# A change to a kernel

A Trainium2 kernel in raw Bass. Each change is traced through the code before it is run; then its result is given, and at the end why.

## The inputs

From the reference program:

~~~python
D_MODEL = 1024
BATCH = 1
SEQ = 512
DEPTH = 1
HG_HEADS = 4
HG_KDIM = 128
HG_VDIM = 128
HG_KWIDTH = HG_HEADS * HG_KDIM
HG_WIDTH = HG_HEADS * HG_VDIM
DA_HEADS = 4
DA_HEAD_DIM = 64
DA_WIDTH = DA_HEADS * 2 * DA_HEAD_DIM
MIX_WIDTH = HG_WIDTH + DA_WIDTH
IN_SIZES = (HG_KWIDTH, HG_KWIDTH, HG_WIDTH, HG_WIDTH, DA_WIDTH, DA_WIDTH, DA_WIDTH)
IN_WIDTH = sum(IN_SIZES)
D_FF = -(-8 * D_MODEL // (3 * 256)) * 256
CHUNK = 64
Q_BLOCK = 128
EPS = 1e-6
N_MOD = 6
HEAD_DIM = 64
NSA_HEADS = 8
NSA_KV_GROUPS = 2
NSA_REP = NSA_HEADS // NSA_KV_GROUPS
SB_HEADS = 8
CMP_BLOCK = 32
CMP_STRIDE = 16
CMP_HIDDEN = 2 * HEAD_DIM
SEL_BLOCK = 64
SEL_TOPK = 8
WINDOW = 512
SEL_Q_CHUNK = 64
D_FF_2 = -(-8 * D_MODEL // (3 * 256)) * 256
RMS_EPS = 1e-6
NEG_INF = -1e30
FORCE_PRIORITY = 1e4
ATTN_SCALE = 1.0 / math.sqrt(HEAD_DIM)
NSA_Q_DIM = NSA_HEADS * HEAD_DIM
NSA_KV_DIM = 6 * NSA_KV_GROUPS * HEAD_DIM
NSA_GATE_DIM = 3 * NSA_HEADS
SB_QKV_DIM = 3 * SB_HEADS * HEAD_DIM
def setup_inputs(seed=0):
    out = dict(first_inputs(seed))
    for name, value in second_inputs(seed + 1).items():
        if name != "x":
            out[name + "_2"] = value
    return out
def setup_inputs(seed=0):
    import zlib
    import numpy as np
    out = dict(_drawn_inputs(seed))
    spreads = {}
    factors = {'b_ada': 4.121,
     'norm1_w': 7.383,
     'hgrn_gnorm_w': 8.0,
     'diff_lambda_q1': 4.001,
     'diff_lambda_k1': 64.0,
     'diff_lambda_q2': 64.0,
     'diff_subln_w': 64.0,
     'norm2_w': 8.0,
     'cmp_pos_k_2': 200.0,
     'cmp_pos_v_2': 23.843,
     'diff_lambda_k2': 8.0}
    for name, (base, spread) in spreads.items():
        noise = np.random.default_rng([zlib.crc32(name.encode()), seed]).standard_normal(out[name].shape)
        drawn = base * np.exp(spread * noise) if base else spread * noise
        out[name] = __import__('jax').numpy.asarray(drawn.astype(out[name].dtype))
    for name, factor in factors.items():
        out[name] = (out[name] * factor).astype(out[name].dtype)
    return out
~~~

## The kernel

This version passes the check below. Parts that the changes do not touch are left out, as marked.

~~~python
from contextlib import ExitStack
import concourse.bass as bass
from concourse import mybir
F32 = mybir.dt.float32
F32R = mybir.dt.float32r
I32 = mybir.dt.int32
ALU = mybir.AluOpType
ACT = mybir.ActivationFunctionType
AX_X = mybir.AxisListType.X
ds = bass.ds
P = 128
T = 512
NT = T // P
D = 1024
KT = D // P
# ... lines 16 to 18 left out
NSA_H, GROUPS, REP, HD = 8, 2, 4, 64
# ... lines 20 to 30 left out
CLAMP, SQ_SCALE, SQ_BACK, SQ_OVER = 2.0 ** 64, 2.0 ** -34, 2.0 ** 68, 2.0 ** 60
B_ADA, NORM_A, NORM_B, NORM_F, LB, GNORM, SUBLN = 0, 48, 56, 64, 72, 80, 81
POS_K, POS_V = 72, 88
U1, H1, Y1 = 0, 1, 1
FRONT, FSLOTS, MSLOTS = 8, 8, 4
# ... lines 36 to 51 left out
def build(nc, t_in, out):
    PH, UNITS = plan()
    ctx = ExitStack()
    with ctx:
        base = 1280
        here = [base]
        def at(name, shape, dt=F32, where=None):
            n = 4
            for s in shape[1:]:
                n *= s
            off = here[0] if where is None else where
            if where is None:
                here[0] += (n + 31) // 32 * 32
            return nc.alloc_sbuf_tensor_at(name, shape, dt, offset=off)
        res = at("res", [P, KT, T])
        u_at = here[0]
        uh = at("uh", [P, KT, T], F32R)
        ul = at("ul", [P, KT, T], F32R)
# ... lines 70 to 76 left out
        ones = at("ones", [P, P])
        vt1 = at("vt1", [P, P])
        vt2 = at("vt2", [P, P])
        mod1 = at("mod1", [P, 48])
        mod2 = at("mod2", [P, 48])
        gain = at("gain", [P, 4, KT])
        lamv = at("lamv", [P, 4, HD])
        tiny = at("tiny", [P, 64])
        n_at = here[0]
        ssq = at("ssq", [P, T])
        sq = at("sq", [P, 2, T])
        rstd = at("rstd", [P, T])
        tn = at("tn", [P, 4, T])
        here[0] += 256
        r_at = here[0]
        K2 = 4 * T
# ... lines 93 to 98 stand in the diff
        fh = [at(f"fh{n}", [P, KT * P], F32R, where=w + 2 * K2) for n, w in enumerate(f_at)]
        p1 = at("p1", [P, 28, T], where=r_at)
        mixh = at("mixh", [P, KT, T], F32R, where=r_at + 28 * K2)
        mixl = at("mixl", [P, KT, T], F32R, where=r_at + 36 * K2)
        h_at = r_at + 28 * K2
# ... lines 104 to 178 left out
        lsc = tiny[:, 10:34]
        rv = tiny[:, 40:44]
        epst = tiny[:, 44:45]
        eps2, rcolr = tiny[:, 38:39], tiny[:, 34:38]
        std, rcol, stdr = tiny[:, 50:54], tiny[:, 54:58], tiny[:, 58:62]
        B = [ctx.enter_context(nc.psum_tensor(f"bank{i}", [P, T], F32)) for i in range(8)]
        def sem(name):
            return ctx.enter_context(nc.semaphore(name))
        x_in, vec_in, lam_in = [sem(f"x_in{j}") for j in range(NT)], sem("vec_in"), sem("lam_in")
# ... lines 188 to 194 stand in the diff
        w_in = [sem("w_in0"), sem("w_in1")]
        w_hi, w_split = sem("w_hi"), sem("w_split")
        unit_done = sem("unit_done")
        drain_a, drain_v = sem("drain_a"), sem("drain_v")
        sq_ok, ssq_ok = sem("sq_ok"), sem("ssq_ok")
        n_sum, n_std, n_col, n_rstd = sem("n_sum"), sem("n_std"), sem("n_col"), sem("n_rstd")
# ... lines 201 to 203 left out
        n_t, n_uh, n_ul = sem("n_t"), sem("n_uh"), sem("n_ul")
# ... lines 205 to 319 left out
        def _(sp):
            def load_unit(ph, i, c):
# ... lines 322 to 324 left out
                sp.wait_ge(w_split, u - 1)
                sp.dma_start(wraw[:, slot, 0:nk * P], src).then_inc(w_in[slot], 16)
            def load_mod(j):
                if j < 16 + MSLOTS:
                    sp.wait_ge(unit_done, FRONT + U1)
                else:
                    sp.wait_ge(mod_done, j - MSLOTS + 1)
                t = j % 48
                sp.dma_start(ada[:, j % MSLOTS, :], ADA[j // 48][t * P:(t + 1) * P, :]).then_inc(ada_in[j % MSLOTS], 16)
# ... lines 334 to 337 left out
            def load_front_mod(q):
                k, tile = q // 2, q // 2 + (0 if q % 2 else KT)
                if q >= FSLOTS:
                    sp.wait_ge(mod_done, q - FSLOTS + 1)
                sp.dma_start(ada0[:, q % FSLOTS, :], ADA[0][tile * P:(tile + 1) * P, :]).then_inc(ada0_in[q % FSLOTS], 16)
            def load_front_unit(n):
# ... lines 344 to 362 stand in the diff
                def body(i):
                    for c in range(ph.units):
                        load_unit(ph, i, c)
                        if isinstance(i, int):
# ... lines 367 to 372 left out
                else:
                    over(sp, name, body, peel=bool(tail))
# ... lines 375 to 384 left out
            def compress_weights():
                sp.wait_ge(n_rstd, 2)
                for n, (w1, w2) in enumerate((("cmp_w1_k_2", "cmp_w2_k_2"), ("cmp_w1_v_2", "cmp_w2_v_2"))):
                    sp.dma_start(w1c[:, n], t_in[w1][0].rearrange("(j p) h -> p j h", p=P)).then_inc(c_in, 16)
                    sp.dma_start(w2c[:, 2 * n, :], t_in[w2][0]).then_inc(c_in, 16)
# ... lines 390 to 402 left out
            for j in (0, 1, 2, 3):
                sp.wait_ge(o_row[j], 2)
                sp.dma_start(out[0, j * P:(j + 1) * P, :], outb[:, j, :]).then_inc(stored, 16)
            sp.wait_ge(stored, 16 * NT)
        @block.gpsimd
        def _(g):
# ... lines 409 to 421 left out
            def add_square(k, t):
                g.wait_ge(sq_ok, KT * (k - 1) + t + 1)
                if t == 1:
                    if k > 1:
                        g.wait_ge(n_sum, k - 1)
                    nc.gpsimd.tensor_tensor(ssq[:], sq[:, 0], sq[:, 1], ALU.add).then_inc(ssq_ok, 1)
                else:
                    g.wait_ge(ssq_ok, 6 * (k - 1) + t - 1)
                    nc.gpsimd.tensor_tensor(ssq[:], ssq[:], sq[:, t % 2], ALU.add).then_inc(ssq_ok, 1)
            def add_raw_square(t):
                g.wait_ge(sqr_ok, t + 1)
                if t == 1:
                    nc.gpsimd.tensor_tensor(ssr[:], sqr[:, 0], sqr[:, 1], ALU.add).then_inc(ssr_ok, 1)
                else:
                    g.wait_ge(ssr_ok, t - 1)
                    nc.gpsimd.tensor_tensor(ssr[:], ssr[:], sqr[:, t % 2], ALU.add).then_inc(ssr_ok, 1)
# ... lines 438 to 440 left out
            g.wait_ge(n_ul, KT)
# ... lines 442 to 455 left out
            g.wait_ge(n_ul, KT * 3)
            g.wait_ge(r_sum, 1)
            g.wait_ge(c_in, 64)
            for n, pos in enumerate((POS_K, POS_V)):
# ... lines 460 to 463 left out
                for level, k in enumerate((8, 4, 2, 1)):
                    g.wait_ge(c_pos, 5 * n + level + 1)
                    dst = wpos[:, 0:k] if k > 1 else wfin[:, n:n + 1]
                    nc.gpsimd.tensor_tensor(dst, wpos[:, 0:k], wpos[:, k:2 * k], ALU.add).then_inc(c_pos, 1)
# ... lines 468 to 493 left out
        def _(pe):
# ... lines 495 to 504 left out
            def passes_both(banks, slots, rh, rl, n_before):
                for k in range(KT):
                    pe.wait_ge(n_ul, n_before + k + 1)
# ... lines 508 to 585 left out
            def norm(k):
                pe.wait_ge(ssq_ok, 6 * k)
                for j in range(NT):
                    nc.tensor.matmul(B[4][:, j:j + 1], ssq[:, j * P:(j + 1) * P], ones[:, 0:1], start=(j == 0),
                                     stop=False, skip_group_check=True)
                pe.wait_ge(sq_ok, KT * k)
                for j in range(NT):
                    mm = nc.tensor.matmul(B[4][:, j:j + 1], sq[:, 1, j * P:(j + 1) * P], ones[:, 0:1], start=False,
                                          stop=(j == NT - 1), skip_group_check=True)
                mm.then_inc(n_sum, 1)
            def spread(bank, column, ready, n, signal):
                pe.wait_ge(ready, n)
                for j in range(NT):
                    mm = nc.tensor.transpose(bank[:, j * P:(j + 1) * P], column[:, j:j + 1].broadcast_to([P, P]),
# ... lines 600 to 609 stand in the diff
                nc.tensor.matmul(B[n][:], a[:, kk], uh[:, k, :], start=(k == 0), stop=False)
                nc.tensor.matmul(B[n][:], a[:, kk], ul[:, k, :], start=False, stop=False)
                mm = nc.tensor.matmul(B[n][:], b[:, kk], uh[:, k, :], start=False, stop=(k == KT - 1))
                if k == KT - 1:
                    mm.then_inc(unit_done, 1)
            for k in range(KT):
                begun = min(2 * k, FRONT)
# ... lines 617 to 623 stand in the diff
                for n in range(min(begun + 2, FRONT)):
                    front_tile(n, k)
            def a1_slot(p):
                ph = PH["a1"]
                for n, k in (divmod(x, KT) for x in range(SLOT_END[p - 1] if p else 0, SLOT_END[p])):
# ... lines 629 to 633 left out
                    nc.tensor.matmul(bank[:], a, uh[:, k, :], start=(k == 0), stop=False)
                    nc.tensor.matmul(bank[:], a, ul[:, k, :], start=False, stop=False)
                    mm = nc.tensor.matmul(bank[:], wl[:, slot, k * P:(k + 1) * P], uh[:, k, :], start=False,
# ... lines 637 to 639 left out
            for h in range(HEADS1):
                q, k, v = p1[:, h, :], p1[:, 4 + h, :], p1[:, 8 + h, :]
                pe.wait_ge(drain_a, max(FRONT, DRAINED[8 + h]))
# ... lines 643 to 793 left out
            out1_first(7)
            ph = PH["out1"]
            for t in range(KT):
                slot = take(ph, 0, t)
                if t < 3:
                    pe.wait_ge(mx_f, HEADS1 + (3, 4, 2)[t])
                passes(OUT1_BANKS[t], slot, NT, mixh, mixl, NT, t < 3, True, (mx_l, NT) if t == 0 else None)
            norm(1)
            spread(B[7], rcol, n_col, 2, n_rstd)
            ffn("ff1", KT, H1)
            down("down1", 0)
            norm(2)
            spread(B[7], rcol, n_col, 3, n_rstd)
            simple("kc2", uh, ul, 2 * KT)
            pe.wait_ge(ssr_ok, 7)
            for j in range(NT):
                mm = nc.tensor.matmul(B[6][:, j:j + 1], ssr[:, j * P:(j + 1) * P], ones[:, 0:1], start=(j == 0),
                                      stop=(j == NT - 1), skip_group_check=True)
            mm.then_inc(r_sum, 1)
            simple("qa2", uh, ul, part=(0, 1))
            spread(B[6], rcolr, r_col, 1, r_rstd)
            pe.wait_ge(c_in, 64)
            pe.wait_ge(drain_a, PH["kc2"].a0 + 2)
            for n in range(2):
                for jj in range(16):
                    nc.tensor.matmul(B[4 + n][:, 0:GROUPS * NCMP].rearrange("p (g n) -> p g n", g=GROUPS),
                                     w1c[:, n, jj, :],
                                     kds[:, n, :, 2 * jj:2 * jj + CSTRIDE * (NCMP - 1) + 1:CSTRIDE],
                                     start=(jj == 0), stop=False, skip_group_check=True)
                pe.wait_ge(c_pos, 5 * n + 5)
                mm = nc.tensor.matmul(B[4 + n][:, CPAD * GROUPS:CPAD * GROUPS + 1], wfin[:, n, :], ones[:, 0:1],
                                      start=False, stop=True, skip_group_check=True)
                mm.then_inc(c_h, 1)
            simple("qa2", uh, ul, part=(1, 2))
# ... lines 828 to 907 left out
            def pair_output(m):
# ... lines 909 to 912 left out
                if first and br == 0:
                    for ab in range(2):
                        r = (2 * pair + ab) % REP
                        nc.tensor.matmul(B[0][64 * ab:64 * ab + 64, :], vc[CPAD * r:CPAD * (r + 1), pair // 2, :],
                                         wct[CPAD * r:CPAD * (r + 1), pair // 2, :], start=True, stop=False,
                                         skip_group_check=True)
# ... lines 919 to 972 left out
            for i in range(ph.iters):
                for c in range(4):
                    slot = take(ph, i, c)
                    if c < 2:
                        pe.wait_ge(drain_a, ph.a0 + max(0, 2 * i + c - 1))
                        passes(B[c], slot, KT, uh, ul, 0, True, True)
                    else:
                        pe.wait_ge(drain_v, ph.d0 + 2 * i + c - 3)
                        passes(B[c], slot, 4, mih, mil, 4 * (c - 2), True, True)
            out_proj("out2", yh, yl, (y_l, 0))
            norm(3)
            spread(B[7], rcol, n_col, 4, n_rstd)
            ffn("ff2", 3 * KT, H1 + FT)
            down("down2", FT, tiles_out=True)
            turn_out(KT - 2)
            norm(4)
            pe.wait_ge(o_last, 1)
            for j in range(NT):
                mm = nc.tensor.transpose(B[5 + j % 2][:, j * P:(j + 1) * P],
# ... lines 992 to 994 left out
        def _(act):
            A = nc.scalar.activation
            def square(k, t, scale=SQ_ROOT):
# ... lines 998 to 1002 left out
                A(sq[:, t % 2], res[:, t, :], ACT.Square, scale=scale).then_inc(sq_ok, 1)
            def raw_square(t):
                if t >= 2:
                    act.wait_ge(ssr_ok, max(t - 2, 1))
                A(sqr[:, t % 2], res[:, t, :], ACT.Square, scale=SQ_ROOT).then_inc(sqr_ok, 1)
            def norm_std(k, bias=epst):
                act.wait_ge(n_sum, k)
                A(std, B[4][:, 0:NT], ACT.Sqrt, bias=bias).then_inc(n_std, 1)
            def norm_u(nu, shift):
                for t in range(KT):
                    act.wait_ge(n_t, KT * (nu - 1) + t + 1)
                    A(uh[:, t, :], tn[:, t % 4], ACT.Identity, bias=shift[:, t:t + 1]).then_inc(n_uh, 1)
# ... lines 1015 to 1029 left out
            def final_squares(k):
                ph = PH["down2"]
                for t in range(KT):
                    act.wait_ge(drain_v, ph.d0 + t + 1)
                    square(k, t)
                    if t < KT - 1:
                        if t >= 2:
                            act.wait_ge(o_t, t - 1)
                        A(resw[:, t % 2], res[:, t, :], ACT.Copy, scale=vt2[:, NORM_F + t:NORM_F + t + 1]).then_inc(o_n, 1)
                    if t:
                        act.wait_ge(o_t, t)
                        A(outb[:, :, (t - 1) * P:t * P], B[2 + (t - 1) % 2][:].rearrange("p (j f) -> p j f", j=NT),
                          ACT.Copy).then_inc(o_c, 1)
            def ffn(name, base):
                ph = PH[name]
                def body(i):
# ... lines 1046 to 1048 left out
                    A(hh[:, ds(i, 1), :].rearrange("p a t -> p (a t)"), hf[:, 0], ACT.Copy).then_inc(hh_ok, 1)
                over(act, name, body)
            act.wait_ge(c_land[0], 16)
            A(scb[:, 0, :], scb[:, 0, :], ACT.Silu).then_inc(c_silu, 1)
            nc.scalar.preload_act_table(ACT.Sqrt)
# ... lines 1054 to 1075 stand in the diff
                A(p1[:, TILES["a1"][n], :], B[(ph.u0 + n) % 2][:], ACT.Copy).then_inc(drain_a, 1)
            def log_decay(h):
                act.wait_ge(g_k, h + 1)
                A(ff[:], ff[:], ACT.Ln).then_inc(g_ln, 1)
            def exp_level(h, lv):
                act.wait_ge(g_x, 9 * h + lv + 1)
                if lv < 7:
                    m = LEVELS[lv]
                    xv = xx[:, lv % 2].rearrange("p (n c) -> p n c", c=2 * m)
                    A(xv[:, :, m:2 * m], xv[:, :, m:2 * m], ACT.Exp)
                    A(xv[:, :, 0:m], xv[:, :, 0:m], ACT.Exp, scale=-1.0).then_inc(g_e, 1)
                else:
                    src, dst = (bb[:], xx[:, 1]) if lv == 7 else (xx[:, 0], xx[:, 0])
                    A(dst, src, ACT.Exp).then_inc(g_e, 1)
# ... lines 1090 to 1092 left out
            for n, tile in enumerate(TILES["in1"]):
# ... lines 1094 to 1097 left out
                A(p1[:, tile, :], B[n][:], ACT.Sigmoid if 4 <= tile < 8 else ACT.Copy).then_inc(drain_a, 1)
                if n == 6:
                    exp_level(0, 0)
            for h in range(HEADS1):
                act.wait_ge(g_turn, 2 * h + 1)
                A(vtm[:], B[3][:], ACT.Copy).then_inc(g_turned, 1)
# ... lines 1104 to 1111 left out
                A(kht[:], B[3][:], ACT.Copy).then_inc(g_turned, 1)
                if h + 1 < HEADS1:
                    exp_level(h + 1, 0)
                else:
# ... lines 1116 to 1119 left out
                    A(scb[:, 1, :], scb[:, 1, :], ACT.Silu).then_inc(c_silu, 1)
                act.wait_ge(g_o, h + 1)
                A(p1[:, 8 + h, :], B[2][:], ACT.Copy)
                for c in range(NT):
                    if h or c:
                        act.wait_ge(ss_ok, 4 * h + c)
                    mm = A(junk[:, 0:P], B[2][:, c * P:(c + 1) * P], ACT.Square,
                           scale=SQ_SCALE, accum_out=ssh[:, 4 * h + c:4 * h + c + 1])
# ... lines 1128 to 1130 left out
            A(rsh[:, 0:16], ssh[:, 0:16], ACT.Sqrt, bias=epst, scale=SQ_BACK / P).then_inc(rs_ok, 1)
# ... lines 1132 to 1139 left out
            def da_taken(m):
# ... lines 1141 to 1144 left out
                A(wt1[m % 2][:, 0:ZLEN[i]], B[2 + m % 2][:, 0:ZLEN[i]], ACT.Copy).then_inc(wt_ok, 1)
# ... lines 1146 to 1151 left out
            for m in range(DA_TILES_N + 3):
                if m - 1 in HG_AT:
                    h = HG_AT[m - 1]
                    act.wait_ge(mx_f, h + 1)
                    A(mixh[:, h, :], p1[:, 12 + h, :], ACT.Copy).then_inc(mx_h, 1)
                if m >= 6 and m % NT == 2:
                    h = m // NT - 1
                    act.wait_ge(pv_ok, 4 * h + 4)
                    A(p1[:, 24 + h, :], B[0][:], ACT.Copy).then_inc(o_kept, 1)
                if m in V_AT:
                    h = V_AT[m]
                    act.wait_ge(v_turn, h + 1)
                    A(vd1[:, h % 2], spare(m)[:], ACT.Copy).then_inc(v_turned, 1)
# ... lines 1165 to 1170 left out
                if m < 12 and m % 2:
                    n = m // 2
                    act.wait_ge(unit_done, PH["da1"].u0 + n + 1 + U1)
                    A(p1[:, TILES["da1"][n], :], B[1][:], ACT.Copy).then_inc(drain_a, 1)
# ... lines 1175 to 1177 left out
            A(rsh[:, 16:32], ssh[:, 16:32], ACT.Sqrt, bias=epst, scale=SQ_BACK / P).then_inc(rs_ok, 1)
            for h in range(HEADS1):
                act.wait_ge(mx_f, HEADS1 + h + 1)
                A(mixh[:, HEADS1 + h, :], p1[:, 16 + h, :], ACT.Copy).then_inc(mx_h, 1)
# ... lines 1182 to 1185 left out
            A(wfs[:], wfs[:], ACT.Sqrt).then_inc(wf_ok, 1)
# ... lines 1187 to 1202 left out
            A(stdr, B[6][:, 0:NT], ACT.Sqrt, bias=epst).then_inc(r_std, 1)
            drain("qa2", qa, 0, ACT.Copy, part=(0, 1))
# ... lines 1205 to 1212 left out
            drain("qa2", qa, 0, ACT.Copy, part=(1, 2))
            act.wait_ge(c_kv, 1)
            A(kc[:], B[2][:, 0:GROUPS * CPAD].rearrange("p (g n) -> p g n", g=GROUPS), ACT.Copy).then_inc(c_kvc, 1)
            A(vc[:], B[3][:, 0:P].rearrange("p (g d) -> p g d", g=GROUPS), ACT.Copy).then_inc(c_kvc, 1)
# ... lines 1217 to 1242 left out
            A(zcf, zcf, ACT.Exp, scale=SCALE).then_inc(c_e, 1)
# ... lines 1244 to 1249 left out
            def fill_drain(m):
# ... lines 1251 to 1255 left out
                if ph.name == "b2":
                    A(qkvb[:, n, :], B[1][:], ACT.Copy).then_inc(drain_a, 1)
                else:
                    A(gs[:, n // 2 + 4 * (n % 2), :], B[1][:], ACT.Sigmoid).then_inc(drain_a, 1)
            def take_pair(m):
                act.wait_ge(a_pv, m + 1)
                A(mih[:, closes(m), :], B[0][:], ACT.Copy).then_inc(mh_ok, 1)
            def pair_taken(m):
# ... lines 1264 to 1266 left out
                for ab in range(2):
                    act.wait_ge(a_t, 2 * m + ab + 1)
                    A(wt2[2 * (m % 2) + ab][:, 0:ZLEN[i]], B[2 + ab][:, 0:ZLEN[i]], ACT.Copy).then_inc(a_wt, 1)
# ... lines 1270 to 1277 left out
            def pair_sigmoids(m):
                i, n = work(m)[2], m - NSA_TILES
                for ab in range(2):
# ... lines 1281 to 1284 left out
                    A(kp[2 * (m % 2) + ab][:, 0:ZLEN[i]], bank, ACT.Sigmoid, scale=-SCALE).then_inc(sb_s, 1)
                    act.wait_ge(a_t, 2 * (m - 3) + ab + 1)
                    A(zt[2 * (m % 3) + ab][:, 0:ZLEN[i]], bank, ACT.Sigmoid, scale=SCALE).then_inc(sb_s, 1)
            for m in range(ATT_TILES + 3):
# ... lines 1289 to 1299 left out
                if m == 0:
                    act.wait_ge(c_t, 1)
                    A(wct[:, 0], B[2][:], ACT.Copy)
                    A(wct[:, 1], B[3][:], ACT.Copy).then_inc(c_wt, 1)
                fill_drain(m)
            act.wait_ge(ml_ok, 8)
            for i in range(KT):
# ... lines 1307 to 1313 left out
                A(yh[:, i, :], yf[:, 0], ACT.Copy).then_inc(y_h, 1)
            nc.scalar.preload_act_table(ACT.Sqrt)
            residual_squares("out2", 3)
            norm_std(3)
            norm_u(3, mod2[:, 24:32])
            ffn("ff2", FT)
            nc.scalar.preload_act_table(ACT.Sqrt)
            final_squares(4)
            norm_std(4)
            act.wait_ge(n_col, 5)
            act.wait_ge(o_c, KT - 1)
            act.wait_ge(o_t, KT)
            for j in (1, 3):
                A(outb[:, j, 0:D - P], outb[:, j, 0:D - P], ACT.Copy, scale=rcol[:, j:j + 1]).then_inc(o_row[j], 1)
                A(outb[:, j, D - P:D], B[5 + j % 2][:, j * P:(j + 1) * P], ACT.Copy, scale=rcol[:, j:j + 1]).then_inc(o_row[j], 1)
        @block.vector
        def _(v):
            V = nc.vector
            seq = [0]
            def split(u, slot, landed=None, nk=KT):
                v.wait_ge(w_in[slot], 16 * (u // 2 + 1 - FRONT // 2) if landed is None else landed)
                if isinstance(u, int) and u < FRONT + 2:
                    v.wait_ge(unit_done, u - FRONT + 1 + U1)
# ... lines 1337 to 1341 left out
                V.tensor_tensor(wl[:, slot, 0:n], wraw[:, slot, 0:n], wh[:, slot, 0:n].bitcast(F32),
                                ALU.subtract).then_inc(w_split, 1)
# ... lines 1344 to 1346 left out
            def ahead(ph, i, c, nk=KT):
                uc = ph.u0 + c + 1
                landed = None if isinstance(i, int) else i * (8 * ph.units) + 16 * (uc // 2 + 1 - FRONT // 2)
                split(i * ph.units + uc, uc % 2, landed, nk)
            def modulation(j):
                m, t, slot = j // 48, j % 48, j % MSLOTS
                modt, vt = (mod1, vt1) if m == 0 else (mod2, vt2)
                v.wait_ge(ada_in[slot], 16 * ((j - 16) // MSLOTS + 1))
                if j == 48:
                    v.wait_ge(c_silu, 2)
                V.tensor_tensor_reduce(ada[:, slot, :], ada[:, slot, :], scb[:, m, :], 1.0, vt[:, t:t + 1],
                                       ALU.mult, ALU.add, modt[:, t:t + 1]).then_inc(mod_done, 1)
            def front_modulation(q):
                t, slot = q // 2 + (0 if q % 2 else KT), q % FSLOTS
                v.wait_ge(ada0_in[slot], 16 * (q // FSLOTS + 1))
                V.tensor_tensor_reduce(ada0[:, slot, :], ada0[:, slot, :], scb[:, 0, :], 1.0, vt1[:, t:t + 1],
                                       ALU.mult, ALU.add, mod1[:, t:t + 1]).then_inc(mod_done, 1)
            def front_rest(n):
                v.wait_ge(w_hi, n + 1)
                raw, hi, lo = ((wraw[:, n, :], wh[:, n, :], wl[:, n, :]) if n < 2
                               else (fraw[n - 2][:], fh[n - 2][:], fl[n - 2][:]))
                V.tensor_tensor(lo, raw, hi.bitcast(F32), ALU.subtract).then_inc(w_split, 1)
# ... lines 1369 to 1382 left out
            def add_residual(name, gates, skip_last=False):
                ph = PH[name]
                per = ph.units // 2
                def body(i, last=False):
                    for t in range(2):
# ... lines 1388 to 1396 left out
                        V.scalar_tensor_tensor(r, B[t][:], gcol, r, op0=ALU.mult, op1=ALU.add).then_inc(drain_v, 1)
# ... lines 1398 to 1407 left out
            def norm_rstd(k):
                v.wait_ge(n_std, k)
                V.reciprocal(rcol, std).then_inc(n_col, 1)
            def norm_u(nu, shift):
                v.wait_ge(gain_ok, nu)
                v.wait_ge(n_rstd, nu)
                for t in range(KT + 1):
                    if t < KT:
                        if KT * nu + t >= 4:
                            v.wait_ge(n_ul, KT * nu + t - 3)
                        V.scalar_tensor_tensor(tn[:, t % 4], res[:, t, :], gain[:, nu, t:t + 1], B[7][:],
                                               op0=ALU.mult, op1=ALU.mult).then_inc(n_t, 1)
                    if t:
                        s = t - 1
                        v.wait_ge(n_uh, KT * nu + s + 1)
                        V.scalar_tensor_tensor(ul[:, s, :], tn[:, s % 4], shift[:, s:s + 1],
                                               uh[:, s, :].bitcast(F32), op0=ALU.add,
                                               op1=ALU.subtract).then_inc(n_ul, 1)
            def gains(nu, modt, vt, norm_row, sc_col):
                V.scalar_tensor_tensor(gain[:, nu, :], modt[:, sc_col:sc_col + 8], 1.0,
                                       vt[:, norm_row:norm_row + 8], op0=ALU.add, op1=ALU.mult).then_inc(gain_ok, 1)
            def ffn(name, base):
                ph = PH[name]
                def body(i, begun=False):
# ... lines 1432 to 1438 left out
                    V.tensor_tensor(hl[:, ds(i, 1), :].rearrange("p a t -> p (a t)"), hf[:, 0],
                                    hh[:, ds(i, 1), :].rearrange("p a t -> p (a t)").bitcast(F32),
                                    ALU.subtract).then_inc(hl_ok, 1)
# ... lines 1442 to 1448 left out
            def link(ins):
                ins.then_inc(setup_v, 1)
                sv[0] += 1
                v.wait_ge(setup_v, sv[0])
# ... lines 1453 to 1466 left out
            def level_masks(levels):
                for lv in levels:
                    m = LEVELS[lv]
                    mlink(V.tensor_scalar(ge, xor, float(m), None, ALU.is_ge))
# ... lines 1471 to 1508 stand in the diff
                    link(V.tensor_tensor(lbs, lsc[:, 4:8], lsc[:, 16:20], ALU.mult))
                    link(V.tensor_scalar(oml, lbs, -1.0, 1.0, ALU.mult, ALU.add))
                    link(V.tensor_tensor(lsc[:, 22:23], lsc[:, 20:21], lsc[:, 21:22], ALU.subtract))
                    link(V.tensor_scalar(nlam, lsc[:, 22:23], LAMBDA_INIT, -1.0, ALU.add, ALU.mult))
            level_masks(range(5, 7))
# ... lines 1514 to 1516 left out
            def forget(h):
                fk = p1[:, 4 + h, :]
                v.wait_ge(drain_a, DRAINED[4 + h])
                V.tensor_scalar(ff[:], fk, oml[:, h:h + 1], lbs[:, h:h + 1], ALU.mult, ALU.add).then_inc(g_f, 1)
                v.wait_ge(g_f, h + 1)
                V.tensor_scalar(fk, ff[:], -1.0, 1.0, ALU.mult, ALU.add).then_inc(g_k, 1)
            def decay_sums(h):
                v.wait_ge(g_ln, h + 1)
                V.tensor_tensor_scan(bb[:], rmask[:], ff[:], 0.0, ALU.mult, ALU.add).then_inc(g_bb, 1)
                v.wait_ge(g_bb, h + 1)
            def exponents(lv):
# ... lines 1528 to 1531 left out
                V.tensor_tensor(xv, bv, ref, ALU.subtract).then_inc(g_x, 1)
# ... lines 1533 to 1537 left out
            for h in range(HEADS1):
# ... lines 1539 to 1582 left out
                V.tensor_tensor(xx[:, 0].rearrange("p (c t) -> p c t", c=NT),
                                bb[:].rearrange("p (c t) -> p c t", c=NT)[:, :, P - 1:P].broadcast_to([P, NT, P]),
                                bb[:].rearrange("p (c t) -> p c t", c=NT), ALU.subtract).then_inc(g_x, 2)
# ... lines 1586 to 1604 left out
                for c in (1, 2):
                    v.wait_ge(g_s, 3 * h + c)
                    V.scalar_tensor_tensor(st[:, c, :], st[:, c - 1, :], xx[:, 1, c * P + P - 1:c * P + P],
                                           B[3][:, c * P:(c + 1) * P], op0=ALU.mult, op1=ALU.add).then_inc(g_s, 1)
# ... lines 1609 to 1631 left out
            def da_weights(m):
# ... lines 1633 to 1639 left out
                V.scalar_tensor_tensor(b, a, r[:, 0:1], b, op0=ALU.mult, op1=ALU.add).then_inc(w_ok, 1)
# ... lines 1641 to 1668 left out
            def mix_rest(h):
                v.wait_ge(mx_h, h + 1)
                V.tensor_tensor(mixl[:, h, :], p1[:, 12 + h, :], mixh[:, h, :].bitcast(F32),
                                ALU.subtract).then_inc(mx_l, 1)
            def add_out1(ph, t, bank):
                v.wait_ge(unit_done, ph.u0 + t + 1 + U1)
                V.scalar_tensor_tensor(res[:, t, :], bank[:], mod1[:, 16 + t:17 + t], res[:, t, :],
                                       op0=ALU.mult, op1=ALU.add).then_inc(drain_v, 1)
# ... lines 1677 to 1761 left out
            V.reciprocal(rcolr, stdr).then_inc(r_col, 1)
# ... lines 1763 to 1770 left out
            for n in range(2):
# ... lines 1772 to 1774 left out
                V.tensor_scalar(hx[:, n], B[4 + n][:, 0:GROUPS * NCMP], hb[:, n:n + 1], None,
                                ALU.add).then_inc(c_hx, 1)
# ... lines 1777 to 1785 left out
            for b in range(2):
                ins = V.tensor_tensor(zc[:, :, b:NSA_H:2, :],
# ... lines 1788 to 1793 left out
            V.tensor_tensor(z3, z3, cmx.unsqueeze(2).broadcast_to([P, 32, CPAD]), ALU.subtract).then_inc(c_v, 1)
# ... lines 1795 to 1811 left out
            def rest_of_pair(pair):
                v.wait_ge(mh_ok, pair + 1)
                V.tensor_tensor(mil[:, pair, :], B[0][:], mih[:, pair, :].bitcast(F32),
                                ALU.subtract).then_inc(ml_ok, 1)
# ... lines 1816 to 1854 left out
            def pair_masked(m):
                i = work(m)[2]
                v.wait_ge(a_z, m + 1)
                for ab in range(2):
                    zd = B[4 + 2 * (m % 2) + ab][:, i * P:(i + 1) * P]
                    V.tensor_tensor(zd, zd, nst[:], ALU.add).then_inc(sb_m, 1)
# ... lines 1861 to 1892 left out
            def y_rest(i):
                v.wait_ge(y_h, i + 1)
                V.tensor_tensor(yl[:, i, :], yf[:, 0], yh[:, i, :].bitcast(F32), ALU.subtract).then_inc(y_l, 1)
            unit_after(PH["mergeA"], 0, 0)
            rest_of_pair(7)
            for i in range(KT):
# ... lines 1899 to 1912 left out
                V.tensor_tensor(yf[:, 0], ms[:, 0], ms[:, 1], ALU.add).then_inc(y_f, 1)
            y_rest(KT - 1)
            gains(3, mod2, vt2, NORM_B, 32)
# ... lines 1916 to 1921 left out
            add_residual("down2", mod2[:, 40:48], skip_last=True)
            k = KT - 1
            v.wait_ge(drain_v, PH["down2"].d0 + KT)
            v.wait_ge(o_t, k - 1)
            V.tensor_scalar(resw[:, k % 2], res[:, k, :], vt2[:, NORM_F + k:NORM_F + k + 1], None,
                            ALU.mult).then_inc(o_last, 1)
            norm_rstd(4)
            v.wait_ge(n_col, 5)
            v.wait_ge(o_t, KT)
            v.wait_ge(o_c, KT - 1)
            for j in (0, 2):
                V.tensor_scalar(outb[:, j, 0:D - P], outb[:, j, 0:D - P], rcol[:, j:j + 1], None,
                                ALU.mult).then_inc(o_row[j], 1)
                V.tensor_scalar(outb[:, j, D - P:D], B[5 + j % 2][:, j * P:(j + 1) * P], rcol[:, j:j + 1], None,
                                ALU.mult).then_inc(o_row[j], 1)
# ... lines 1937 to 1943 left out
def kernel(**inputs):
# ... lines 1945 to 1976 left out
    arrays, t_in = {}, {}
    for name, a in laid.items():
        a = _np.ascontiguousarray(a)
        arrays[f"in_{name}_dram"] = a
        t_in[name] = nc.dram_tensor(f"in_{name}_dram", a.shape, _mybir.dt.from_np(a.dtype), kind="ExternalInput").ap()
# ... lines 1982 to 1985 left out
~~~

## The check

Each version is built for the chip and then run in the instruction-level simulator with its race detector on. The run must end, and the outputs must be finite and agree with the reference within bounds. A version can fail by a data race, a semaphore race, a deadlock, NaN or inf, wrong values, a read of memory that it has not written, or a refusal by the build. The simulator fills memory that was never written with NaN and refuses most reads of bytes that still belong to an earlier tile. The race detector takes semaphore waits and drains, with what follows from them, as order. Queue order serves between TensorE's matmuls and transposes, except in the row-tile case below; on another engine it does not order a compute instruction's write after an earlier compute instruction's read, whatever the distance. It also counts as data races, when nothing orders them, two engines on one PSUM bank and 32-partition quadrant, reads included; two matmuls from different row tiles of one tiling mode into one bank and quadrant; and two Pool instructions in which different Q7 cores both read or both write the same 16 partitions, the cores being counted from each operand's start partition. A wait on an engine's compute instruction covers its earlier compute instructions. Most reads of SBUF or PSUM bytes last written under another tensor's name are refused, padding included.

## Change 1, to the kernel above

~~~diff
--- before.py
+++ after.py
@@ -93,6 +93,7 @@
         s_at = r_at + 44 * K2
         ada0 = at("ada0", [P, FSLOTS, D], where=r_at + 28 * K2)
         sqf = at("sqf", [P, 4, T], where=s_at)
+        xn = at("xn", [P, KT, T], where=r_at)
         f_at = [r_at + (10 + 4 * n) * K2 for n in range(4)] + [a_at, a_at + 4 * K2]
         fraw = [at(f"fraw{n}", [P, KT * P], where=w) for n, w in enumerate(f_at)]
         fl = [at(f"fl{n}", [P, KT * P], F32R, where=w) for n, w in enumerate(f_at)]
@@ -188,7 +189,8 @@
         c_land, c_silu = [sem("c_land0"), sem("c_land1")], sem("c_silu")
         f_in = [sem(f"f_in{n}") for n in range(FRONT)]
         ada0_in, ada_in = [sem(f"ada0_in{n}") for n in range(FSLOTS)], [sem(f"ada_in{n}") for n in range(MSLOTS)]
-        x_sq, x_sum, x_std, x_t, gain0_ok = sem("x_sq"), sem("x_sum"), sem("x_std"), sem("x_t"), sem("gain0_ok")
+        x_sq, x_add, x_sum, x_std, x_col = sem("x_sq"), sem("x_add"), sem("x_sum"), sem("x_std"), sem("x_col")
+        x_rstd, xn_ok, gain0_ok, x_t = sem("x_rstd"), sem("xn_ok"), sem("gain0_ok"), sem("x_t")
         mod_done = sem("mod_done")
         const_ok = sem("const_ok")
         setup_v, setup_a = sem("setup_v"), sem("setup_a")
@@ -344,19 +346,21 @@
                 src, nk = unit_source("in1", n // 2, n % 2, sp.snap)
                 sp.dma_start(wraw[:, n, :] if n < 2 else fraw[n - 2][:], src).then_inc(f_in[n], 16)
             sp.dma_start(scb[:, 0, :], t_in["c"].broadcast_to([P, D])).then_inc(c_land[0], 16)
+            sp.dma_start(vt1[:], t_in["vec_1"]).then_inc(vec_in, 16)
             for j in range(NT):
                 sp.dma_start(res[:, 2 * j:2 * j + 2, :],
                              t_in["x"].rearrange("(k p) t -> p k t", p=P)[:, 2 * j:2 * j + 2, :]).then_inc(x_in[j], 16)
-            sp.dma_start(vt1[:], t_in["vec_1"]).then_inc(vec_in, 16)
-            sp.dma_start(vt2[:], t_in["vec_2"]).then_inc(vec_in, 16)
-            sp.dma_start(lamv[:].rearrange("p a d -> p (a d)"),
-                         t_in["lam"].broadcast_to([P, 4 * HD])).then_inc(lam_in, 16)
             for k in range(KT):
                 load_front_mod(2 * k)
                 load_front_mod(2 * k + 1)
                 if k < FRONT // 2:
                     load_front_unit(2 * k)
                     load_front_unit(2 * k + 1)
+                if k == 1:
+                    sp.dma_start(lamv[:].rearrange("p a d -> p (a d)"),
+                                 t_in["lam"].broadcast_to([P, 4 * HD])).then_inc(lam_in, 16)
+                if k == 4:
+                    sp.dma_start(vt2[:], t_in["vec_2"]).then_inc(vec_in, 16)
             sp.dma_start(scb[:, 1, :], t_in["c_2"].broadcast_to([P, D])).then_inc(c_land[1], 16)
             def gemm(name, tail=None):
                 ph = PH[name]
@@ -600,10 +604,12 @@
                                              ident[:])
                 mm.then_inc(signal, 1)
             pe.wait_ge(const_ok, 5)
-            for k in range(KT):
-                pe.wait_ge(x_sq, k + 1)
-                mm = nc.tensor.matmul(B[7][:], ones[:], sqf[:, k % 4, :], start=(k == 0), stop=(k == KT - 1))
-                mm.then_inc(x_sum, 1)
+            pe.wait_ge(x_add, KT - 1)
+            for j in range(NT):
+                mm = nc.tensor.matmul(B[6][:, j:j + 1], ssq[:, j * P:(j + 1) * P], ones[:, 0:1], start=(j == 0),
+                                      stop=(j == NT - 1), skip_group_check=True)
+            mm.then_inc(x_sum, 1)
+            spread(B[7], rcol, x_col, 1, x_rstd)
             def front_tile(n, k):
                 a, b = (wh[:, n, :], wl[:, n, :]) if n < 2 else (fh[n - 2][:], fl[n - 2][:])
                 kk = slice(k * P, (k + 1) * P)
@@ -617,7 +623,7 @@
                 for n in range(begun, min(begun + 2, FRONT)):
                     pe.wait_ge(w_split, n + 1)
                     if n == 7:
-                        pe.wait_ge(x_std, 1)
+                        pe.wait_ge(xn_ok, KT)
                     for kk in range(k):
                         front_tile(n, kk)
                 pe.wait_ge(n_ul, k + 1)
@@ -1054,22 +1060,29 @@
             for k in range(KT):
                 act.wait_ge(x_in[k // 2], 16)
                 if k >= 4:
-                    act.wait_ge(x_sum, k - 3)
+                    act.wait_ge(x_add, max(k - 4, 1))
                 A(sqf[:, k % 4, :], res[:, k, :], ACT.Square, scale=SQ_ROOT).then_inc(x_sq, 1)
-            act.wait_ge(x_sum, KT)
+            act.wait_ge(x_sum, 1)
             act.wait_ge(const_ok, 5)
-            A(rstd[:], B[7][:], ACT.Sqrt, bias=epst).then_inc(x_std, 1)
-            act.wait_ge(setup_v, 5)
-            A(lsc[:, 4:12], lsc[:, 4:12], ACT.Exp)
-            A(lsc[:, 20:22], lsc[:, 20:22], ACT.Exp).then_inc(setup_a, 1)
+            A(std, B[6][:, 0:NT], ACT.Sqrt, bias=epst).then_inc(x_std, 1)
             for k in range(KT):
+                if k == 2:
+                    act.wait_ge(setup_v, 5)
+                    A(lsc[:, 4:12], lsc[:, 4:12], ACT.Exp)
+                    A(lsc[:, 20:22], lsc[:, 20:22], ACT.Exp).then_inc(setup_a, 1)
                 for n in (2 * k, 2 * k + 1):
                     if n < FRONT:
                         act.wait_ge(f_in[n], 16)
                         A(wh[:, n, :] if n < 2 else fh[n - 2][:], wraw[:, n, :] if n < 2 else fraw[n - 2][:],
                           ACT.Copy).then_inc(w_hi, 1)
+                act.wait_ge(gain0_ok, k + 1)
+                act.wait_ge(xn_ok, k + 1)
+                if k >= 4:
+                    act.wait_ge(n_ul, k - 3)
+                A(tn[:, k % 4], xn[:, k, :], ACT.Identity, bias=mod1[:, k:k + 1],
+                  scale=gain[:, 0, k:k + 1]).then_inc(x_t, 1)
                 act.wait_ge(x_t, k + 1)
-                A(uh[:, k, :], tn[:, k % 4], ACT.Identity, bias=mod1[:, k:k + 1]).then_inc(n_uh, 1)
+                A(uh[:, k, :], tn[:, k % 4], ACT.Copy).then_inc(n_uh, 1)
             def a1_drain(n):
                 ph = PH["a1"]
                 act.wait_ge(unit_done, ph.u0 + n + 1 + U1)
@@ -1471,38 +1484,61 @@
                     mlink(V.tensor_scalar(lt, xor, float(2 * m), None, ALU.is_lt))
                     mlink(V.tensor_tensor(ge, ge, lt, ALU.mult))
                     mlink(V.tensor_tensor(lmask[:, lv, :], ge, gtm, ALU.mult))
-            l0, l1 = vt1[:, LB:LB + 4], vt1[:, LB + 4:LB + 8]
-            level_masks(range(5))
-            v.wait_ge(vec_in, 32)
-            link(V.tensor_tensor(lsc[:, 0:4], l0, l1, ALU.max))
-            link(V.tensor_tensor(lsc[:, 4:8], l0, lsc[:, 0:4], ALU.subtract))
-            link(V.tensor_tensor(lsc[:, 8:12], l1, lsc[:, 0:4], ALU.subtract))
-            v.wait_ge(lam_in, 16)
-            for m in range(2):
-                link(V.tensor_tensor_reduce(lamv[:, 2 * m, :], lamv[:, 2 * m, :], lamv[:, 2 * m + 1, :], 1.0, 0.0,
-                                            ALU.mult, ALU.add, lsc[:, 20 + m:21 + m]))
-            v.wait_ge(x_std, 1)
-            V.reciprocal(rstd[:], rstd[:]).then_inc(n_col, 1)
-            v.wait_ge(c_silu, 1)
-            v.wait_ge(n_col, 1)
-            for k in range(KT):
+            def add_x_square(k):
+                v.wait_ge(x_sq, k + 1)
+                if k == 1:
+                    V.tensor_tensor(ssq[:], sqf[:, 0, :], sqf[:, 1, :], ALU.add).then_inc(x_add, 1)
+                else:
+                    v.wait_ge(x_add, k - 1)
+                    V.tensor_tensor(ssq[:], ssq[:], sqf[:, k % 4, :], ALU.add).then_inc(x_add, 1)
+            def front_gain(k):
                 front_modulation(2 * k)
                 front_modulation(2 * k + 1)
                 v.wait_ge(mod_done, 2 * k + 2)
                 V.scalar_tensor_tensor(gain[:, 0, k:k + 1], mod1[:, KT + k:KT + k + 1], 1.0,
                                        vt1[:, NORM_A + k:NORM_A + k + 1], op0=ALU.add, op1=ALU.mult).then_inc(gain0_ok, 1)
-                v.wait_ge(gain0_ok, k + 1)
-                if k >= 4:
-                    v.wait_ge(n_ul, k - 3)
-                V.scalar_tensor_tensor(tn[:, k % 4], res[:, k, :], gain[:, 0, k:k + 1], rstd[:],
-                                       op0=ALU.mult, op1=ALU.mult).then_inc(x_t, 1)
+            def x_normed(k):
+                V.tensor_tensor(xn[:, k, :], res[:, k, :], B[7][:], ALU.mult).then_inc(xn_ok, 1)
+            def front_low(k):
+                v.wait_ge(n_uh, k + 1)
+                V.tensor_tensor(ul[:, k, :], tn[:, k % 4], uh[:, k, :].bitcast(F32), ALU.subtract).then_inc(n_ul, 1)
+            level_masks(range(5))
+            for k in range(1, KT):
+                add_x_square(k)
+            v.wait_ge(vec_in, 16)
+            v.wait_ge(c_silu, 1)
+            front_gain(0)
+            v.wait_ge(x_std, 1)
+            V.reciprocal(rcol, std).then_inc(x_col, 1)
+            front_rest(0)
+            v.wait_ge(x_rstd, 1)
+            x_normed(0)
+            front_rest(1)
+            front_low(0)
+            x_normed(1)
+            front_gain(1)
+            for k in range(1, KT):
+                if k < FRONT // 2:
+                    front_rest(2 * k)
+                    front_rest(2 * k + 1)
+                    front_low(k)
                 for n in (2 * k, 2 * k + 1):
-                    if n < FRONT:
-                        front_rest(n)
-                v.wait_ge(n_uh, k + 1)
-                V.scalar_tensor_tensor(ul[:, k, :], tn[:, k % 4], mod1[:, k:k + 1], uh[:, k, :].bitcast(F32),
-                                       op0=ALU.add, op1=ALU.subtract).then_inc(n_ul, 1)
-                if k == 4:
+                    if n < KT:
+                        x_normed(n)
+                if k + 1 < KT:
+                    front_gain(k + 1)
+                if k >= FRONT // 2:
+                    front_low(k)
+                if k == 1:
+                    l0, l1 = vt1[:, LB:LB + 4], vt1[:, LB + 4:LB + 8]
+                    link(V.tensor_tensor(lsc[:, 0:4], l0, l1, ALU.max))
+                    link(V.tensor_tensor(lsc[:, 4:8], l0, lsc[:, 0:4], ALU.subtract))
+                    link(V.tensor_tensor(lsc[:, 8:12], l1, lsc[:, 0:4], ALU.subtract))
+                    v.wait_ge(lam_in, 16)
+                    for m in range(2):
+                        link(V.tensor_tensor_reduce(lamv[:, 2 * m, :], lamv[:, 2 * m, :], lamv[:, 2 * m + 1, :], 1.0, 0.0,
+                                                    ALU.mult, ALU.add, lsc[:, 20 + m:21 + m]))
+                if k == 6:
                     v.wait_ge(setup_a, 1)
                     link(V.tensor_tensor(lsc[:, 12:16], lsc[:, 4:8], lsc[:, 8:12], ALU.add))
                     link(V.reciprocal(lsc[:, 16:20], lsc[:, 12:16]))
~~~

### Trace

1. The hunks, in order.
   - Memory: new `xn`, 8 tiles of 2048 B at `r_at`, the bytes of `p1` tiles 0 to 7.
   - Semaphores: adds `x_add`, `x_col`, `x_rstd`, `xn_ok`; `x_sq`, `x_sum`, `x_std`, `x_t`, `gain0_ok` stay.
   - SP: `vt1` load goes before `res`; `lamv` load goes to k == 1, `vt2` load to k == 4. Both vector loads increment `vec_in` by 16.
   - PE front: eight ones-matmuls into B[7] become four column matmuls from `ssq` into B[6], then `spread(B[7], rcol, x_col, 1, x_rstd)`.
   - PE n == 7: the gate becomes `xn_ok` 8.
   - ACT: `sqf` reuse waits on `x_add`; Sqrt reads B[6] into `std`; the lambda Exps move to k == 2; ACT now writes `tn` and copies it to `uh`.
   - Vector: adds squares into `ssq`, takes the reciprocal into `rcol` signalling `x_col`, writes `xn`, and reorders gains, splits and links. The `n_col` increment and `vec_in` 32 wait go.

2. Does `xn` overlap live front data? It covers units 0 to 8 of K2 from `r_at`. `f_at` begins at unit 10 and ends at 26, `ada0` takes 28 to 44, `sqf` starts at 44. The printed tensors are disjoint. ACT's read of `xn[:, k, :]` is followed by `act.wait_ge(x_t, k + 1)` on ACT, so ACT's later `p1` drains are ordered after it. Lines 104 to 178, which may place others there, are left out.

3. Are the `vec_in` increments racing? `v.wait_ge(vec_in, 16)` precedes `front_gain(0)`, which gives `mod_done` 1 and 2. On SP, `load_front_mod(8)` and `(9)` wait for `mod_done` 1 and 2, and only then is `vt2` issued. The second load cannot help meet the wait for 16.

4. Who now waits for `vt2` to land? The removed `v.wait_ge(vec_in, 32)` covered it. `modulation(48)` reads `vt2` after `ada_in[slot]` and `c_silu` 2, neither of which belongs to the `vt2` load. The Trainium skill's DMA page says completion is not FIFO per issuing engine: a later k = 1 DMA's semaphore reaching 16 says nothing about an earlier k = 16 DMA's other 15 engines. No printed line waits for 32. Lines 1369 to 1382, 1514 to 1516 and others are left out, so this race stays possible, not proved.

5. Squares. Vector k=1 adds slots 0 and 1 after `x_sq` 2 and makes `x_add` 1. k=2 waits for `x_add` 1 and makes 2; k=7 makes 7. ACT at k=4 and k=5 waits for 1 (slots 0 and 1 read), at k=6 for 2 (slot 2 read), at k=7 for 3 (slot 3 read). PE waits for `KT - 1` = 7. The ring closes.

6. Banks. Column j=0 has start=True and clears the written bits of B[6]; columns 1 to 3 then find clear bits and overwrite, as the skill's PSUM page allows for disjoint columns. ACT reads B[6] after `x_sum` 1. Could `front_tile(6, 0)` write B[6] during that read? PE has passed `x_col` 1, which Vector gives after `x_std` 1, so no. B[7] is read by eight `x_normed` calls, and n == 7 waits for `xn_ok` 8. Vector makes 2 before the loop, 4 at k=1, 6 at k=2, 8 at k=3, none needing that PE step. Both banks close.

7. Front loop liveness.
   - k=0: ACT gives `w_hi` 1 and 2, then needs `gain0_ok` 1 and `xn_ok` 1. Vector supplies both before `front_low(0)`.
   - ACT k=2 waits for `setup_v` 5. Vector makes it at the end of k=1, having needed only `w_hi` 4 and `n_uh` 2, both from ACT k=1.
   - k=4: ACT needs `gain0_ok` 5, made in Vector k=3, and `n_ul` 1.
   - k=7: ACT needs `n_ul` 4 and `gain0_ok` 8, the latter made in Vector k=6 along with the wait for `setup_a` 1.
   - SP's q=15 waits for `mod_done` 8, made by `front_gain(3)`.
   No cycle in the front.

8. Values. `tn` is now `xn * gain + shift`, `uh` its F32R copy, and `ul` is `tn - uh`. This is the same split as before. Slot reuse waits for `n_ul` k-3, which follows both reads of the old `tn`.

9. What counted the removed increment? Before, `V.reciprocal(rstd[:], rstd[:]).then_inc(n_col, 1)` gave `n_col` 1 at the front. The later source is `norm_rstd(k)`: `V.reciprocal(rcol, std).then_inc(n_col, 1)`. With four norms that made 5, matching the unchanged `act.wait_ge(n_col, 5)` and `v.wait_ge(n_col, 5)`. PE's unchanged waits are 2, 3 and 4 in `spread(B[7], rcol, n_col, 2, n_rstd)` and its successors. The offset of one is exactly the front increment.

10. Run norm 1 after the change. `n_col` is 0 on arrival. PE `norm(1)` makes `n_sum` 1, ACT makes `n_std` 1, `norm_rstd(1)` makes `n_col` 1. PE then waits in `spread` for `n_col` 2. The next increment is in `norm_rstd(2)`, which waits for `n_std` 2, which needs `n_sum` 2 from PE's `norm(2)`, which stands behind the blocked `spread`. Could a hunk renumber a wait or add an increment? The new reciprocal increments `x_col` only, and no hunk touches the later spreads. A left-out extra increment would disagree with the old total of 5. The suspicion stands: PE never leaves this wait, `n_rstd` never reaches 1, and Vector's `norm_u(1)` waits too.

11. Weighing. The front rewrite is sound in its printed ordering. The loss of the `n_col` offset stops every schedule at the first later norm. The `vt2` read is possibly unordered and might be met earlier, but rests on left-out lines. The certain fault ranks first, so the forecast is a hang at `spread(B[7], rcol, n_col, 2, n_rstd)`.

Verdict before the run: it deadlocks (chance of passing: 3 in 100).

### Result

The version deadlocked.

~~~text
DeadlockException: Deadlock detected!
simulate(): machine quiescent with 21 timeline(s) still parked — deadlock:
  core 0 I-2573: parked on SemWait { wait: SyncWait { sync_type: semaphore, id: 153, ant_name: Some("n_col"), wait_mode: sem_ge_imm, wait_value: Some(2), wait_reg: None }, receive_overhead_ns: 29 }
  core 0 I-358: parked on SemWait { wait: SyncWait { sync_type: semaphore, id: 145, ant_name: Some("w_split"), wait_mode: sem_ge_imm, wait_value: Some(47), wait_reg: None }, receive_overhead_ns: 0 }
  core 0 I-6689: parked on SemWait { wait: SyncWait { sync_type: semaphore, id: 163, ant_name: Some("n_t"), wait_mode: sem_ge_imm, wait_value: Some(1), wait_reg: None }, receive_overhead_ns: 8 }
[cut]
~~~

## Trying a fix

Steps 9 and 10 found this fault: I-2573, parked on `n_col` 2, fits PE's norm-1 `spread`, and the `n_t` 1 wait fits ACT's `norm_u(1)` behind it. The cut message adds `w_split` 47, likely downstream. Restoring the front increment keeps every later count; step 4's missing `vec_in` 32 is mended too.

~~~diff
--- before.py
+++ after.py
@@ -190,5 +190,5 @@
         f_in = [sem(f"f_in{n}") for n in range(FRONT)]
         ada0_in, ada_in = [sem(f"ada0_in{n}") for n in range(FSLOTS)], [sem(f"ada_in{n}") for n in range(MSLOTS)]
-        x_sq, x_add, x_sum, x_std, x_col = sem("x_sq"), sem("x_add"), sem("x_sum"), sem("x_std"), sem("x_col")
+        x_sq, x_add, x_sum, x_std = sem("x_sq"), sem("x_add"), sem("x_sum"), sem("x_std")
         x_rstd, xn_ok, gain0_ok, x_t = sem("x_rstd"), sem("xn_ok"), sem("gain0_ok"), sem("x_t")
         mod_done = sem("mod_done")
@@ -610,5 +610,5 @@
                                       stop=(j == NT - 1), skip_group_check=True)
             mm.then_inc(x_sum, 1)
-            spread(B[7], rcol, x_col, 1, x_rstd)
+            spread(B[7], rcol, n_col, 1, x_rstd)
             def front_tile(n, k):
                 a, b = (wh[:, n, :], wl[:, n, :]) if n < 2 else (fh[n - 2][:], fl[n - 2][:])
@@ -1510,5 +1510,5 @@
             front_gain(0)
             v.wait_ge(x_std, 1)
-            V.reciprocal(rcol, std).then_inc(x_col, 1)
+            V.reciprocal(rcol, std).then_inc(n_col, 1)
             front_rest(0)
             v.wait_ge(x_rstd, 1)
@@ -1540,4 +1540,5 @@
                                                     ALU.mult, ALU.add, lsc[:, 20 + m:21 + m]))
                 if k == 6:
+                    v.wait_ge(vec_in, 32)
                     v.wait_ge(setup_a, 1)
                     link(V.tensor_tensor(lsc[:, 12:16], lsc[:, 4:8], lsc[:, 8:12], ALU.add))
~~~

The front reciprocal makes `n_col` 1 and the four norms make 2 to 5, as the unchanged waits expect. `norm_rstd(1)` follows PE's front wait through `n_sum` 1 and `n_std` 1, so the shared count does not race. SP issues the `vt2` load after `mod_done` 2, so `vec_in` 32 closes no cycle at k == 6. The remaining risk is a fault past norm 1 in left-out lines, which the hang hid. Chance of passing: 88 in 100.

The patched version passed the check.

The pass confirms that restoring the front count closes the hang at every norm; the patched version was not run on a chip. The patch cures the fault and keeps the rewrite, giving up only the separate `x_col`. The `vec_in` 32 wait was not tested alone, so its need is unproven. At k == 6 it may hold Vector earlier than `vt2` is needed; `modulation` at `j == 48` is another place. Lowering the later `n_col` waits by one would also mend the count.

## Why change 1 failed

The deciding rule comes from the code: a `wait_ge` opens only if enough increments can precede it. Before the change, the front reciprocal's increment supplied the offset of one between the norm's number and the count its waits ask for. A chip would be harmed too (not run): the Trainium skill's page on debugging hangs lists unsatisfiable semaphore waits as a usual cause.

The trace in hindsight. The forecast was right. Steps 9 and 10 decided it. Step 9 rested on left-out calls for norms 1 to 3, fixed by the old total of 5.

Step 7's "having needed only `w_hi` 4 and `n_uh` 2" is false: Vector k=1 also waits for `lam_in` 16 and, in `front_gain(2)`, for `ada0_in`. SP issues those loads before its first `mod_done` wait, so liveness holds. Step 2 covered four of the six `f_at` places; `a_at` is not printed.

Step 4's `vt2` doubt is not settled by the deadlock. The patched version adds `v.wait_ge(vec_in, 32)` at k == 6, so it lacks that gap; the count alone, without this wait, was not run.

To carry over. When a change moves one increment of a shared counting semaphore to a new name, recount every later absolute wait on the old name, and look for accesses that relied on a removed wait, as `vt2` did on `vec_in` 32.
